# A change to a kernel

A Trainium2 kernel in Tile. Each change is traced through the code before it is run; then its result is given, and at the end why.

## The inputs

From the reference program:

~~~python
D_MODEL = 1024
BATCH = 1
SEQ = 512
DEPTH = 2
N_MIXERS = 2
RMS_EPS = 1e-6
GM_CHUNK = 128
GM_WIDTH = 2 * D_MODEL
GM_GROUPS = 8
GM_GROUP_DIM = GM_WIDTH // GM_GROUPS
RET_QK_DIM = 256
RET_HEADS = D_MODEL // RET_QK_DIM
RET_V_DIM = 2 * D_MODEL // RET_HEADS
RET_CHUNK = 128
ROPE_BASE = 10000.0
D_FF = 4 * D_MODEL
N_A = (DEPTH + 1) // 2
N_B = DEPTH // 2
kernel_name = "hybrid_gmlp_retention_trunk"
_drawn_inputs = setup_inputs
def setup_inputs(seed: int = 0) -> dict:
    key = jax.random.key(seed)
    ks = jax.random.split(key, 16)
    f32 = jnp.float32
    nrm = lambda k, shape, scale: jax.random.normal(k, shape, f32) * scale
    return {
        "x": nrm(ks[0], (BATCH, SEQ, D_MODEL), 1.0),
        "norm_mix_g": 1.0 + nrm(ks[1], (DEPTH, D_MODEL), 0.02),
        "norm_ffn_g": 1.0 + nrm(ks[2], (DEPTH, D_MODEL), 0.02),
        "a_w_in": nrm(ks[3], (N_A, D_MODEL, 2 * GM_WIDTH), D_MODEL ** -0.5),
        "a_b_in": nrm(ks[4], (N_A, 2 * GM_WIDTH), 0.02),
        "a_v_norm_g": 1.0 + nrm(ks[5], (N_A, GM_WIDTH), 0.02),
        "a_w_s": nrm(ks[6], (N_A, GM_GROUPS, GM_CHUNK, GM_CHUNK), GM_CHUNK ** -0.5),
        "a_b_s": 1.0 + nrm(ks[7], (N_A, GM_GROUPS, GM_CHUNK), 0.02),
        "a_w_out": nrm(ks[8], (N_A, GM_WIDTH, D_MODEL), GM_WIDTH ** -0.5),
        "b_w_in": nrm(ks[9], (N_B, D_MODEL, 2 * RET_HEADS * (RET_QK_DIM + RET_V_DIM)), D_MODEL ** -0.5),
        "b_head_norm_g": 1.0 + nrm(ks[10], (N_B, RET_HEADS * RET_V_DIM), 0.02),
        "b_w_out": nrm(ks[11], (N_B, RET_HEADS * RET_V_DIM, D_MODEL), (RET_HEADS * RET_V_DIM) ** -0.5),
        "mlp_w1": nrm(ks[12], (DEPTH, D_MODEL, D_FF), D_MODEL ** -0.5),
        "mlp_w2": nrm(ks[13], (DEPTH, D_FF, D_MODEL), D_FF ** -0.5),
        "final_norm_g": 1.0 + nrm(ks[14], (D_MODEL,), 0.02),
    }
def setup_inputs(seed=0):
    import zlib
    import numpy as np
    out = dict(_drawn_inputs(seed))
    spreads = {}
    factors = {'a_b_in': 2.947,
     'a_v_norm_g': 16.573,
     'a_b_s': 18.127,
     'b_head_norm_g': 147.601,
     'final_norm_g': 23.462,
     'norm_ffn_g': 4.578}
    for name, (base, spread) in spreads.items():
        noise = np.random.default_rng([zlib.crc32(name.encode()), seed]).standard_normal(out[name].shape)
        drawn = base * np.exp(spread * noise) if base else spread * noise
        out[name] = __import__('jax').numpy.asarray(drawn.astype(out[name].dtype))
    for name, factor in factors.items():
        out[name] = (out[name] * factor).astype(out[name].dtype)
    return out
~~~

## The kernel

This version passes the check below. Parts that the changes do not touch are left out, as marked.

~~~python
from contextlib import ExitStack
import numpy as np
import concourse.bass as bass
import concourse.tile as tile
from concourse import mybir
from concourse.masks import make_identity
from concourse._compat import with_exitstack
F32 = mybir.dt.float32
F32R = mybir.dt.float32r
I32 = mybir.dt.int32
AF = mybir.ActivationFunctionType
ALU = mybir.AluOpType
PSUM = bass.MemoryType.PSUM
P = 128
T = 512
D = 1024
KD = D // P
# ... lines 18 to 20 left out
H = 4
DK = 256
DV = 512
# ... lines 24 to 27 left out
        self.adds, self.over, self.next, self.slot, self.split, self.uses = adds, over, None, None, 0, 0
# ... lines 29 to 34 left out
    def __init__(self, raw, view, shape, raws=(), make=None, over=None):
# ... lines 36 to 38 left out
def pieces_f(w, rows, cols):
    out = []
    for c in range(cols[0], cols[1], 256):
        raw = Raw(w[rows[0] : rows[1], c : c + 256].rearrange("(k p) n -> p k n", p=P))
        for i in range(2):
            out.append(Piece(raw, (slice(None), slice(None), slice(i * P, (i + 1) * P)), [P, 8, P]))
    return out
def pieces_t(w, rows, cols, parts=1):
    out = []
    for r in range(rows[0], rows[1], 512):
        raw = Raw(w[r : r + 512, cols[0] : cols[1]].rearrange("(k p) n -> p k n", p=P), parts)
        for i in range(2):
            out.append(Piece(raw, (slice(None), slice(2 * i, 2 * i + 2), slice(None)), [P, 2, 512]))
    return out
def pieces_o(w, rows, cols):
    out = []
    for c in range(cols[0], cols[1], 512):
        raw = Raw(w[rows[0] : rows[1], c : c + 512].rearrange("(k p) n -> p k n", p=P))
        for i in range(2):
            out.append(Piece(raw, (slice(None), slice(None), slice(i * 256, (i + 1) * 256)), [P, 4, 256]))
    return out
@with_exitstack
def trunk(ctx, tc, x, norm_mix_g, norm_ffn_g, a_w_in, a_b_in, a_v_norm_g, a_w_s, a_b_s, a_w_out,
          b_w_in, b_head_norm_g, b_w_out, mlp_w1, mlp_w2, final_norm_g, trig, decay, out):
    nc = tc.nc
    ctx.enter_context(tc.manual_schedule())
    keep = ctx.enter_context(tc.tile_pool(name="keep", bufs=1))
    wts = ctx.enter_context(tc.tile_pool(name="wts", bufs=3))
    bigp = ctx.enter_context(tc.tile_pool(name="bigp", bufs=17))
    work = ctx.enter_context(tc.tile_pool(name="work", bufs=2))
    psum = ctx.enter_context(tc.tile_pool(name="psum", bufs=6, space=PSUM))
# ... lines 70 to 73 left out
    def tmp(name, tag, bufs=2):
        return work.tile([P, T], F32, tag=tag, name=name, bufs=bufs)
    def zt(name):
        return tmp(name, "z", 4)
    def acc(name):
        return psum.tile([P, 512], F32, tag="acc", name=name, bufs=6)
    def mis(name):
        return psum.tile([P, 512], F32, tag="mis", name=name, bufs=2)
    def f32(ap):
        return ap.bitcast(F32)
# ... lines 84 to 88 left out
    wide = keep.tile([P, D], F32, name="wide")
    rbc, r2bc = wide[:, 0:T], wide[:, T:D]
# ... lines 91 to 100 left out
    xT2 = [big([P, 4, T], F32, f"xT{b}") for b in range(2)]
    xT = [xT2[k // 4][:, k % 4, :] for k in range(KD)]
    hH, hL = [None] * KD, [None] * KD
# ... lines 104 to 117 left out
    nc.scalar.copy(out=onesr, in_=rows)
    MIX, FFN, VG, HG, BU = 0, 16, 32, 48, 64
# ... lines 120 to 127 left out
    def place(r):
        a, shape, name = raws.index(r), [P] + list(r.src.shape[1:]), f"raw{raws.index(r)}"
# ... lines 130 to 132 left out
        if used.count("own") < 2:
            r.slot = "own"
            return wts.tile(shape, F32, tag="raw", name=name, bufs=2)
# ... lines 136 to 140 left out
    def load_raws():
        while pos["raw"] < len(raws):
# ... lines 143 to 152 left out
            while r.done < r.parts:
                load_part(r)
            if hold is not None:
                hold.append(r)
# ... lines 157 to 164 left out
        held, hold = hold, None
        for r in held:
            add_up(r)
    def prep_tiles(i):
        p = order[i]
        p.hi = wts.tile(p.shape, F32R, tag="wH", name=f"wH{i}", bufs=4)
        p.lo = wts.tile(p.shape, F32R, tag="wL", name=f"wL{i}", bufs=3)
    def prep(upto, low=None):
        low = upto if low is None else low
        while pos["piece"] < min(upto, len(order)):
# ... lines 175 to 177 left out
            while any(raws.index(r) >= pos["raw"] for r in p.raws):
# ... lines 179 to 183 left out
            nc.scalar.copy(out=p.hi, in_=p.src)
            pos["piece"] += 1
        lower(low)
    def lower(low):
        while pos["low"] < min(low, len(order)):
# ... lines 189 to 194 left out
    def launch(g):
        if next(g, "end") != "end":
            pending.append(g)
    def advance():
        for g in list(pending):
            if next(g, "end") == "end":
                pending.remove(g)
    def flush():
        while pending:
# ... lines 204 to 207 left out
    def step(fn, *ps):
        for p in ps:
            order.append(p)
            for r in p.raws:
                if r not in raws:
                    r.extra = may["extra"]
                    raws.append(r)
            for r in p.raws:
                r.uses += 1
        steps.append((fn, ps))
    def do(fn):
        step(lambda: fn())
    def mm3(ps, ah, al, bh, bl, start, stop, resumed=False):
# ... lines 221 to 226 left out
    def fresh_h(k):
        if k % 4 == 0:
            for h, n in ((hH, "hH"), (hL, "hL")):
                t = big([P, 4, T], F32R, f"{n}{k}")
                h[k : k + 4] = [t[:, i, :] for i in range(4)]
    def norm_split(k, gcol):
        fresh_h(k)
        g = gT[:, gcol + k : gcol + k + 1]
        nc.vector.tensor_scalar_mul(hH[k], xT[k], g)
        nc.vector.scalar_tensor_tensor(out=hL[k], in0=xT[k], scalar=g, in1=f32(hH[k]), op0=ALU.mult, op1=ALU.subtract)
    def squares(k, gcol):
        if k == 0:
            state["ssq"] = tmp(f"ssq{gcol}", "ssq", 1)
            nc.scalar.activation(state["ssq"], xT[k], AF.Square)
        else:
            sq = tmp(f"sq{gcol}_{k}", "sq")
            nc.scalar.activation(sq, xT[k], AF.Square)
# ... lines 244 to 251 left out
    def split(src, name, low=nc.vector):
        tag = "uz" if src.shape[1] == T else "small"
        hi, lo = [work.tile(list(src.shape), F32R, tag=tag, name=f"{name}_{i}", bufs=2) for i in range(2)]
        nc.scalar.copy(out=hi, in_=src)
        low.tensor_tensor(out=lo, in0=src, in1=f32(hi), op=ALU.subtract)
        return hi, lo
    def stats(ssq, dst, scale, name, power=mhalf):
        hi, lo = split(ssq, f"st_{name}", nc.gpsimd)
        yield
        ps = mis(f"st_{name}")
        nc.tensor.matmul(ps, lhsT=onesr, rhs=hi, start=True, stop=False)
        nc.tensor.matmul(ps, lhsT=onesr, rhs=lo, start=False, stop=True)
        own = tmp(f"own_{name}", "uz")
        a = work.tile([P, NT], F32, tag="ms", name=f"ms_{name}", bufs=2)
        nc.vector.tensor_tensor(out=by_token(own), in0=by_token(ps), in1=diag_mask, op=ALU.mult)
        nc.vector.tensor_reduce(out=a, in_=by_token(own), op=ALU.add, axis=mybir.AxisListType.X)
        nc.vector.tensor_scalar(out=a, in0=a, scalar1=scale, scalar2=EPS, op0=ALU.mult, op1=ALU.add)
        nc.gpsimd.tensor_tensor(out=dst, in0=a, in1=power[:, 0:NT], op=ALU.pow)
        yield
    def by_half(v):
        return v.rearrange("p (n j) -> p n j", j=64)
    def wide_stats(ssq, dst, scale, name):
        hi, lo = split(ssq, f"st_{name}", nc.gpsimd)
        yield
        ps = mis(f"st_{name}")
        nc.tensor.matmul(ps, lhsT=onesr, rhs=hi, start=True, stop=False)
        nc.tensor.matmul(ps, lhsT=onesr, rhs=lo, start=False, stop=True)
        own = tmp(f"own_{name}", "uz")
        a, r = [work.tile([P, 8], F32, tag=t, name=f"{t}_{name}", bufs=1) for t in ("wa", "wr")]
        mask = two.unsqueeze(1).broadcast_to([P, 8, 64])
        nc.vector.tensor_tensor(out=by_half(own), in0=by_half(ps), in1=mask, op=ALU.mult)
        nc.vector.tensor_reduce(out=a, in_=by_half(own), op=ALU.add, axis=mybir.AxisListType.X)
        nc.vector.tensor_scalar(out=a, in0=a, scalar1=scale, scalar2=EPS, op0=ALU.mult, op1=ALU.add)
        rsqrt(r, a, 8)
        yield
        part = work.tile([P, 8], F32R, tag="wp", name=f"wp_{name}", bufs=1)
        nc.scalar.copy(out=part, in_=r)
        nc.vector.tensor_sub(out=part[64:P, :], in0=r[64:P, :], in1=f32(part[64:P, :]))
        dg = work.tile([P, T], F32R, tag="uz", name=f"dg_{name}", bufs=2)
        nc.vector.tensor_tensor(out=by_half(dg), in0=mask, in1=f32(part).unsqueeze(2).broadcast_to([P, 8, 64]), op=ALU.mult)
        yield
        ps = mis(f"bc_{name}")
        nc.tensor.matmul(ps, lhsT=onesr, rhs=dg, start=True, stop=True)
        nc.scalar.copy(out=dst, in_=ps)
    def spread(src, dst, name):
        d = []
        for part in split(src, f"sp_{name}"):
            dg = work.tile([P, T], F32R, tag="uz", name=f"dg{len(d)}_{name}", bufs=2)
            nc.vector.tensor_tensor(out=by_token(dg), in0=diag_mask, in1=over_tokens(f32(part)), op=ALU.mult)
            d.append(dg)
        yield
        ps = mis(f"bc_{name}")
        nc.tensor.matmul(ps, lhsT=onesr, rhs=d[0], start=True, stop=False)
        nc.tensor.matmul(ps, lhsT=onesr, rhs=d[1], start=False, stop=True)
        nc.scalar.copy(out=dst, in_=ps)
    def norm(name):
        yield from stats(state["ssq"], r4, 1.0 / D, name)
        yield from spread(r4, rbc, name)
    def norm_squares(name):
        yield from stats(state["ssq"], r2s[:, 0, :], 1.0 / D, name, mone)
        nc.vector.tensor_scalar(out=r2s[:, 1, :], in0=r2s[:, 0, :], scalar1=-1.0, scalar2=0.0, op0=ALU.mult, op1=ALU.add)
    def mm_f(p, ps, bH, bL, ks, last):
        for k in ks:
            mm3(ps, p.hi[:, k, :], p.lo[:, k, :], bH[k], bL[k], k == 0, k == last)
    def mm_o(p, t, ps, bH, bL):
        ts = slice(t * P, (t + 1) * P)
        for k in range(4):
            mm3(ps, p.hi[:, k, ts], p.lo[:, k, ts], bH[:, k, :], bL[:, k, :], k == 0, k == 3)
    def feat(p, bufs, evac, name, behind=None, bank=acc, first=False):
        def run(p):
            ps = bank(name)
            mm_f(p, ps, *bufs(), range(8), 7)
            advance()
            refill()
            if first:
                launch(evac(ps))
            if behind:
                behind()
# ... lines 330 to 340 stand in the diff
            refill()
            if behind:
                behind()
            launch(evacs[0](pa))
            launch(evacs[1](pb))
        step(run, p, q)
    def tokens(plist, bufs, evac, name, behind=None, last=None, banks=(acc,) * 4):
        accs = {}
        behind = behind or {}
        def one(i):
            def run(p):
                if i == 0:
                    for n in range(NT):
                        accs[n] = banks[n](f"{name}_{n}")
                aH, aL = bufs()
                for n in range(NT):
                    s = slice(n * P, (n + 1) * P)
                    for k in range(2):
                        kk = 2 * i + k
                        mm3(accs[n], aH[kk][:, s], aL[kk][:, s], p.hi[:, k, :], p.lo[:, k, :], kk == 0, kk == 7)
                advance()
                refill()
                if i in behind:
                    behind[i]()
                if i == 3:
                    for n in range(NT):
                        launch(evac(n, accs[n]))
            return run
        for i, p in enumerate(plist[:2] if last else plist):
            step(one(i), p)
        if last:
            step(lambda *ps: last(bufs, accs, evac, *ps), *plist[2:])
    def hs():
        return hH, hL
    fresh = set()
    def seven(w, row, col, a, dst, name, plan=range(7), behind={}, after={}, last=None, apart=False, scaled=False, swap=False):
        def part(i, j):
            r, c = row + 512 * i, col + 512 * (1 - j if swap else j)
# ... lines 379 to 384 left out
        parts, banks = {}, {}
        BANK = "acbacda" if apart else "acbacaa"
        FIRST = (0, 1, 2, 5) if apart else (0, 1, 2)
        OUT = [[((0, 0), ALU.add)], [((1, 1), ALU.add)], [((0, 0), ALU.add)], [((0, 1), ALU.subtract)], [((0, 1), ALU.add)],
               [((1, 1), ALU.subtract)], [((1, 0), ALU.add)]]
        if apart:
            OUT[3].append(((1, 1), ALU.subtract))
            OUT[5].append(((1, 0), ALU.add))
        def add_to(m, n, t, op, bank):
            m, n = 2 * m + t, 1 - n if swap else n
            v, sign = dst[n][:, m, :], op == ALU.subtract
# ... lines 396 to 398 left out
            elif scaled:
                nc.vector.scalar_tensor_tensor(out=v, in0=bank, scalar=r2s[:, int(sign), m : m + 1], in1=v, op0=ALU.mult, op1=ALU.add)
            else:
                nc.vector.tensor_tensor(out=v, in0=v, in1=bank, op=op)
        def one(s, i):
            then = dict(zip(plan, plan[1:])).get(s)
            def run(p):
                bk = BANK[s]
                if i == 0 and s in FIRST:
                    banks[bk] = [acc(f"sm{name}{bk}{t}") for t in range(2)]
                for t in range(2):
                    for k in range(2):
                        kk = 2 * i + k
                        mm3(banks[bk][t], *parts[s](kk, t), p.hi[:, k, :], p.lo[:, k, :], s in FIRST and kk == 0, kk == 3, True)
                advance()
                refill()
                if i == 0 and then is not None:
                    form(then)
                if (s, i) in behind:
                    behind[s, i]()
                if i == 1:
                    for (m, n), op in OUT[s]:
                        for t in range(2):
                            add_to(m, n, t, op, banks[bk][t])
                        fresh.discard((1 - n if swap else n, m))
                    if s in after:
                        after[s]()
            return run
        def ending(p, q):
            (m, n), op = OUT[plan[-1]][0]
            for t in range(2):
                bk = banks[BANK[plan[-1]]][t]
                for kk in range(4):
                    r = (p, q)[kk // 2]
                    mm3(bk, *parts[plan[-1]](kk, t), r.hi[:, kk % 2, :], r.lo[:, kk % 2, :], False, kk == 3, True)
                add_to(m, n, t, op, bk)
                last(t)
        def form(s):
            if s not in parts:
                parts[s] = a(s)
        turns = [lambda s=s: [step(one(s, i), pl[s][i]) for i in range(2)] for s in plan]
        if last:
            turns[-1] = lambda: step(ending, *pl[plan[-1]])
        return t1, form, turns
    lo_t, hi_t = slice(0, T // 2), slice(T // 2, T)
    def half(v):
        return v.rearrange("p (k t) -> p k t", t=T // 2)
    def side_split(sp):
        return lambda k, t: tuple(sp[:, j, k, t * P : (t + 1) * P] for j in range(2))
    def side_acts(b, name):
        sums = {}
# ... lines 450 to 457 stand in the diff
            elif s == 3:
                nc.vector.tensor_sub(out=sums["s", c], in0=sums["s", c], in1=block(0, lo_t, c))
            elif s == 4:
                nc.vector.tensor_add(out=sums["s", c], in0=sums["s", c], in1=block(1, lo_t, c))
            else:
                sums["d", c] = half(tmp(f"sd{name}{c}", "sq"))
                nc.vector.tensor_sub(out=sums["d", c], in0=block(0, lo_t, c), in1=block(0, hi_t, c))
                return sums["d", c]
            return sums["s", c]
# ... lines 467 to 472 stand in the diff
            for c in range(2):
                hi, lo = (sp[:, j, 2 * c : 2 * c + 2, :] for j in range(2))
                nc.vector.tensor_sub(out=lo, in0=vs[c], in1=f32(hi))
            return side_split(sp)
        return make
    def side_h(gcol, name):
        sums = {}
        def g(k):
            return gT[:, gcol + k : gcol + k + 1]
        def scaled(c, k0, ts):
            t = half(sums["all"][:, 2 + c, :])
            for i in range(2):
                k = k0 + 2 * c + i
                nc.scalar.activation(t[:, i, :], xT[k][:, ts], AF.Copy, scale=g(k))
            return t
        def combine(out, c, k0, ts, t):
            for i in range(2):
                k = k0 + 2 * c + i
                nc.vector.scalar_tensor_tensor(out=out[:, i, :], in0=xT[k][:, ts], scalar=g(k), in1=t[:, i, :], op0=ALU.mult, op1=ALU.subtract)
        def make(s):
            if s in (0, 2, 6):
                k0, t0 = ((0, 0), None, (4, 0), None, None, None, (4, 2))[s]
                return lambda k, t: tuple(v[k0 + k][:, (t0 + t) * P : (t0 + t + 1) * P] for v in (hH, hL))
            sp = big([P, 2, 4, T // 2], F32R, f"sp{name}{s}")
            if s == 1:
                sums["all"] = big([P, 4, T], F32, f"sa{name}")
            vs = []
            for c in range(2):
                if s in (1, 5):
                    t = scaled(c, *((4, hi_t) if s == 1 else (0, hi_t)))
                if s == 5:
                    v = t
                    combine(v, c, 0, lo_t, v)
                else:
                    v = half(sums["all"][:, c, :])
                    if s == 1:
                        combine(v, c, 0, hi_t, t)
                    else:
                        combine(v, c, 0 if s == 3 else 4, lo_t, v)
                nc.scalar.activation(sp[:, 0, 2 * c : 2 * c + 2, :], v, AF.Copy, scale=-1.0 if s == 3 else 1.0)
                vs.append(v)
            for c in range(2):
                hi, lo = (sp[:, j, 2 * c : 2 * c + 2, :] for j in range(2))
                if s == 3:
                    nc.vector.scalar_tensor_tensor(out=lo, in0=vs[c], scalar=-1.0, in1=f32(hi), op0=ALU.mult, op1=ALU.subtract)
                else:
                    nc.vector.tensor_sub(out=lo, in0=vs[c], in1=f32(hi))
            return side_split(sp)
# ... lines 521 to 535 left out
    def columns(src, lo, hi):
        n = hi - lo
        ps = mis(f"g_t{lo}")
        nc.tensor.transpose(ps[:, 0:n], src[0:n, :], ident[0:n, 0:n])
        nc.vector.tensor_copy(gT[:, lo:hi], ps[:, 0:n])
    def x_chunk(k, first=None):
        ps = (mis, acc)[k // 2 % 2](f"xt{k}")
        for n in range(NT):
            nc.tensor.transpose(ps[:, n * P : (n + 1) * P], xr2[k // 4][:, k // 2 % 2, n, (k % 2) * P : (k % 2 + 1) * P], ident)
        if first:
# ... lines 546 to 548 left out
            nc.vector.tensor_scalar_mul(hH[k], ps, g)
            first[1]()
            nc.vector.scalar_tensor_tensor(out=hL[k], in0=ps, scalar=g, in1=f32(hH[k]), op0=ALU.mult, op1=ALU.subtract)
            nc.scalar.copy(out=xT[k], in_=ps)
        else:
            nc.scalar.copy(out=xT[k], in_=ps)
            norm_split(k, MIX)
    def ws_prep():
        w = bx["ws"]
        for i in range(2):
            ps = mis(f"wst{i}")
            for g in range(4):
                nc.tensor.transpose(ps[:, g * P : (g + 1) * P], w[:, 0, 4 * i + g, :], ident)
            nc.scalar.copy(out=w[:, 1, 4 * i : 4 * i + 4, :], in_=ps.rearrange("p (g t) -> p g t", t=P))
# ... lines 563 to 565 left out
    def evac_v(j):
        def ev(n, ps):
# ... lines 568 to 570 left out
            nc.vector.scalar_tensor_tensor(out=z, in0=ps, scalar=r4[:, n : n + 1], in1=bx[j], op0=ALU.mult, op1=ALU.add)
            nc.scalar.activation(v, z, AF.Gelu_apprx_tanh)
            for _ in range(2 + n if j == 0 else 0):
                yield
            nc.scalar.activation(z, v, AF.Square, accum_out=ssqv[:, n, j : j + 1])
        return ev
    def evac_part(j, ns):
        for n in ns:
            z, v = zt(f"vz{j}_{n}"), v_raw[j][:, n, :]
            nc.vector.scalar_tensor_tensor(out=v, in0=v, scalar=r4[:, n : n + 1], in1=bx[j], op0=ALU.mult, op1=ALU.add)
            nc.scalar.activation(v, v, AF.Gelu_apprx_tanh)
            nc.scalar.activation(z, v, AF.Square, accum_out=ssqv[:, n, j : j + 1])
    def v_stats():
        s = work.tile([P, NT], F32, tag="ms", name="ssv", bufs=2)
        a = work.tile([P, NT], F32, tag="ms2", name="msv", bufs=1)
        nc.vector.tensor_reduce(out=s, in_=ssqv, op=ALU.add, axis=mybir.AxisListType.X)
        nc.vector.tensor_scalar(out=a, in0=s, scalar1=1.0 / GW, scalar2=EPS, op0=ALU.mult, op1=ALU.add)
# ... lines 588 to 593 left out
    def evac_u(f):
        def ev(ps):
# ... lines 596 to 598 left out
            while "rbc" not in state:
                yield
# ... lines 601 to 604 left out
    def gate(f):
        j, c, g = f // 4, f % 4, f // 2
        ps = mis(f"sg{f}")
        for n in range(NT):
            nc.tensor.matmul(ps[:, n * P : (n + 1) * P], lhsT=v_raw[j][:, n, c * P : (c + 1) * P], rhs=bx["ws"][:, 1, g, :], start=True, stop=True)
        def gen():
# ... lines 611 to 614 left out
            nc.vector.scalar_tensor_tensor(
# ... lines 616 to 619 left out
                op0=ALU.mult,
                op1=ALU.add,
            )
            nc.gpsimd.tensor_tensor(out=s, in0=s, in1=gu[j][:, c, :], op=ALU.mult)
            yield
            nc.scalar.copy(out=yH[j][:, c, :], in_=s)
            yield
            nc.vector.tensor_sub(out=yL[j][:, c, :], in0=s, in1=f32(yH[j][:, c, :]))
        launch(gen())
    def evac_x(gcol=None, scaled=False):
        def ev(i, ps):
            if scaled:
                t = tmp(f"xs{i}", "uz")
                nc.vector.tensor_mul(t, ps, r2bc)
                nc.vector.tensor_add(xT[i], xT[i], t)
            else:
                nc.vector.tensor_add(xT[i], xT[i], ps)
# ... lines 637 to 639 left out
    def out_piece(p, i, h, name, gcol=None, between=None, behind=None, act=None, bank=acc, scaled=False):
        ev = evac_x(gcol, scaled)
        hi, lo = act or (yH, yL)
        def run(p):
            for t in range(2):
                ps = bank(f"{name}{h}_{i}{t}")
                mm_o(p, t, ps, hi[h], lo[h])
                if t == 1:
                    advance()
                    refill()
                    if behind:
                        behind()
                elif between:
                    between()
                ev(2 * i + t, ps)
        step(run, p)
    def nxt(g, times=1):
        return lambda: [next(g, None) for _ in range(times)]
    nrm = norm("mix0")
    vl = [pieces_t(win, (0, D), (GW + 512 * j, GW + 512 * (j + 1)), parts=4 if j == 0 else 1) for j in range(4)]
# ... lines 660 to 666 left out
    def first_chunk(k):
        p = order[0]
        x_chunk(k, [lambda: nc.scalar.copy(out=p.hi[:, k, :], in_=p.raws[0].tile[:, k, :]),
                    lambda: nc.vector.tensor_sub(out=p.lo[:, k, :], in0=p.raws[0].tile[:, k, :], in1=f32(p.hi[:, k, :]))])
    def v0(i):
        def run(p):
            if i == 0:
                for n in range(NT):
                    accs0[n] = acc(f"v0_{n}")
            if i in (1, 2):
                two_chunks(i)
            for k in range(2):
# ... lines 679 to 689 left out
                for j, (h, w) in enumerate(((hH, wh), (hH, wl), (hL, wh))):
# ... lines 691 to 707 left out
    ul = [pieces_f(win, (0, D), (512 * j, 512 * (j + 1))) for j in range(4)]
    ol = [pieces_o(a_w_out[0], (512 * j, 512 * (j + 1)), (0, D)) for j in range(4)]
    def U(j, i, f=None, behind=None, bank=acc):
        feat(ul[j][i], hs, evac_u(4 * j + i), f"u{j}_{i}", (lambda: gate(f)) if f is not None else behind, bank)
    def O(j, i, f=None):
        out_piece(ol[j][i], i, j, "o", FFN if j == 3 else None, behind=(lambda: gate(f)) if f is not None else None)
# ... lines 714 to 716 left out
    def begin_v01():
        fresh.update((n, m) for n in range(2) for m in range(2))
# ... lines 719 to 728 left out
    tw, form_w, wprod = seven(win, 0, GW + 512, side_h(MIX, "w"), vq, "w", (0, 2, 1, 3, 4, 5, 6), {
# ... lines 730 to 733 left out
    do(begin_v01)
    i = j = 0
    for what in "puupupuupupupup":
        if what == "p":
            wprod[j]()
            if j == 0:
                raws.append(tw)
            j += 1
        else:
            U(i // 4, i % 4, behind={0: rbc_ready, 1: side_ahead, 5: lambda: load_bias(3, r2bc)}.get(i), bank=mis if i in (0, 2) else acc)
            i += 1
    tokens(vl[3], hs, evac_v(3), "v3", {0: lambda: evac_part(1, (2, 3)), 1: ws_prep})
    may["extra"] = False
    do(lambda: (extra.clear(), advance()))
    U(2, 0)
    do(v_stats)
# ... lines 750 to 754 left out
    do(lambda: v_scale(1))
    U(3, 2, 4)
    U(3, 3, 5)
    for i in range(4):
        O(0, i, 6 + i)
        if i == 0:
            do(lambda: v_scale(2))
    for i in range(4):
        O(1, i, 10 + i)
        if i == 0:
            do(lambda: v_scale(3))
    for i in range(4):
        O(2, i, 14 + i if i < 2 else None)
    do(flush)
    for i in range(4):
        O(3, i)
    may["extra"] = True
    aH, aL, aF, tok = {}, {}, {}, {}
    def evac_n(l, q, i):
        def ev(ps):
            b = 2 * q + i // 4
            if i % 4 == 0:
                aF[b] = big([P, 4, T], F32, f"aF{l}{q}_{i}")
            a = aF[b][:, i % 4, :]
            nc.scalar.activation(a, ps, AF.Relu)
            nc.scalar.activation(a, a, AF.Square)
            return iter(())
        return ev
    def dense(l, hooks):
        pl = pieces_f(mlp_w1[l], (0, D), (0, 1024))
        do(lambda: extra.append(big([P, 2048], F32, f"more{l}")))
        feat_late(pl[0], pl[1], hs, (evac_n(l, 0, 0), evac_n(l, 0, 1)), f"up{l}0", 7)
        for i in range(2, 8):
            feat(pl[i], hs, evac_n(l, 0, i), f"up{l}0_{i}", hooks.get(i))
        for q in range(2):
            pl = pieces_f(mlp_w1[l], (0, D), (1024 * (q + 1), 1024 * (q + 2)))
            _, form, products = seven(mlp_w2[l], 1024 * q, 0, side_acts(2 * q, f"{l}{q}"), tok, f"{l}{q}", scaled=True)
            do(lambda f=form: f(0))
            i = j = 0
            for what in "upupupupupupupu":
                if what == "p":
                    products[j]()
                    j += 1
# ... lines 798 to 811 stand in the diff
        for what in "upupuupuupuuppPpPPPPPP":
            if what == "u":
                feat(pl[i], hs, evac_n(l, 3, i), f"up{l}3_{i}", ahead.get(i), mis)
                i += 1
                if i == 5:
                    raws.append(t3)
                if i == 8:
                    more()
            else:
                left[what].pop(0)()
    nrm_f0 = norm_squares("ffn0")
    def tok0():
# ... lines 824 to 829 stand in the diff
            nc.tensor.transpose(ps[:, n * P : (n + 1) * P], tok[i // 4][:, n, (i % 4) * P : (i % 4 + 1) * P], ident)
        nc.vector.tensor_add(xT[i], xT[i], ps)
# ... lines 832 to 839 stand in the diff
    QW, KW, VW, GWT = 0, H * DK, 2 * H * DK, 2 * H * DK + H * DV
    vF, hooks = {}, {}
    t1, form_v, vprod = seven(bw, 0, VW, side_h(MIX + 8, "v"), vF, "v", (0, 2, 1, 3, 4, 5, 6), hooks)
    def more0():
# ... lines 844 to 850 stand in the diff
    def load_b():
        tab["t"] = big([P, 4, T], F32, "tab")
        tab["raw"] = [zt(f"trg{i}") for i in range(2)]
        for i in range(2):
            nc.sync.dma_start(out=tab["raw"][i], in_=trig[:, i, :])
        load_decay(0)
    def load_decay(h):
        nc.sync.dma_start(out=tab["t"][:, 2:4, :], in_=decay[:, h : h + 2, :])
    def trig_scaled():
        for i in range(2):
            nc.vector.tensor_mul(tab["t"][:, i, :], tab["raw"][i], rbc)
    def split_v(h, ns):
        if 0 in ns:
            vv[h] = [big([P, NT, DV], F32R, f"vv{n}{h}") for n in "HL"]
        for n in ns:
            hi, lo, v = vv[h][0][:, n, :], vv[h][1][:, n, :], vF[h][:, n, :]
            nc.scalar.activation(hi, v, AF.Copy, scale=r4[:, n : n + 1])
            nc.vector.scalar_tensor_tensor(out=lo, in0=v, scalar=r4[:, n : n + 1], in1=f32(hi), op0=ALU.mult, op1=ALU.subtract)
    def rope(h, which, pa, pb):
        cos, sin = tab["t"][:, 0, :], tab["t"][:, 1, :]
        if which == 0:
            qk[h] = (big([P, 4, T], F32R, f"qkH{h}"), big([P, 4, T], F32R, f"qkL{h}"))
        while "tab" not in state:
            yield
        m = [zt(f"m{h}{which}{i}") for i in range(4)]
        nc.vector.tensor_mul(m[0], pa, cos)
        nc.vector.tensor_mul(m[3], pa, sin)
        nc.vector.tensor_mul(m[1], pb, sin)
        nc.vector.tensor_mul(m[2], pb, cos)
# ... lines 880 to 887 stand in the diff
            nc.vector.tensor_sub(out=lo, in0=mm, in1=f32(hi))
    def qk_pieces(h, behind, banks=acc):
        out = []
        for which in range(2):
            c0 = (QW, KW)[which] + h * DK
            pl = pieces_f(bw, (0, D), (c0, c0 + DK))
            got = []
            def evac(ps, which=which, got=got):
                got.append(ps)
                return rope(h, which, *got) if len(got) == 2 else iter(())
            for i in range(2):
                n = 2 * which + i
                out.append(lambda p=pl[i], evac=evac, n=n, bank=(acc, banks)[which]: feat(p, hs, evac, f"qk{h}{n}", behind.get(n), bank, h > 0))
        return out
    def qk_unit(h, behind={}):
        for p in qk_pieces(h, behind):
            p()
    def evac_vv(h):
        def ev(n, ps):
            if n == 0:
                vv[h] = (big([P, NT, DV], F32R, f"vvH{h}"), big([P, NT, DV], F32R, f"vvL{h}"))
            hi, lo = vv[h][0][:, n, :], vv[h][1][:, n, :]
            nc.scalar.activation(hi, ps, AF.Copy, scale=r4[:, n : n + 1])
            nc.vector.scalar_tensor_tensor(out=lo, in0=ps, scalar=r4[:, n : n + 1], in1=f32(hi), op0=ALU.mult, op1=ALU.subtract)
            return iter(())
        return ev
    def scores(h, j):
        if j == 0:
            pp[h] = (big([P, 1280], F32R, f"pH{h}"), big([P, 1280], F32R, f"pL{h}"))
        qh, ql = qk[h]
        n = T - j * P
        ps = mis(f"sc{h}{j}")
        js, iss = slice(j * P, (j + 1) * P), slice(j * P, T)
        for d in range(2):
            mm3(ps[:, :n], qh[:, 2 + d, js], ql[:, 2 + d, js], qh[:, d, iss], ql[:, d, iss], d == 0, d == 1)
        def gen():
# ... lines 924 to 926 left out
            nc.scalar.copy(out=hi, in_=pm[:, :n])
            yield
            nc.vector.tensor_sub(out=lo, in0=pm[:, :n], in1=f32(hi))
        launch(gen())
    def av(h, c):
# ... lines 932 to 935 left out
        ps = mis(f"av{h}{c}")
# ... lines 937 to 940 left out
        def gen():
# ... lines 942 to 950 left out
            if h < 3:
                nc.vector.scalar_tensor_tensor(out=o, in0=ps, scalar=gain, in1=o, op0=ALU.mult, op1=ALU.mult)
                return
            nc.scalar.activation(o, ps, AF.Copy, scale=gain)
            yield
            yield
            nc.vector.tensor_mul(o, o, gt[h][:, c, :])
        launch(gen())
    def head_norm(h):
        yield from wide_stats(state["ssqh"], r2bc, 1.0 / DV, f"h{h}")
    def make_y(h, cs):
# ... lines 962 to 964 left out
        def gen():
            for c in cs:
                nc.vector.tensor_mul(oo[h][:, c, :], oo[h][:, c, :], r2bc)
                nc.scalar.copy(out=yH[h][:, c, :], in_=oo[h][:, c, :])
# ... lines 969 to 971 left out
            yield
        launch(gen())
    def evac_g(h, c):
        def ev(ps):
# ... lines 976 to 979 left out
            nc.scalar.activation(gt[h][:, c, :], z, AF.Silu)
            return iter(())
        return ev
    def v_unit(h, behind=None):
        tokens(pieces_t(bw, (0, D), (VW + h * DV, VW + (h + 1) * DV)), hs, evac_vv(h), f"vv{h}", behind)
    def g_pieces(h, behind={}, banks=(acc,) * 4):
        pl = pieces_f(bw, (0, D), (GWT + h * DV, GWT + (h + 1) * DV))
        return [lambda i=i: feat(pl[i], hs, evac_g(h, i), f"g{h}_{i}", behind.get(i), banks[i]) for i in range(4)]
    def g_unit(h, behind):
        for p in g_pieces(h, behind):
            p()
    def o_unit(h, gcol=None, behind=None):
        behind = behind or {}
        pl = pieces_o(b_w_out[0], (h * DV, (h + 1) * DV), (0, D))
        for i in range(4):
            out_piece(pl[i], i, h, "ro", gcol, between=behind.get((i, 0)), behind=behind.get(i))
    def each(fn, h):
        return {i: (lambda i=i: fn(h, i)) for i in range(4)}
    def finish_head(h):
        g = head_norm(h)
        return {0: nxt(g, 3), (2, 0): nxt(g), 2: lambda: make_y(h, (0, 1)), 3: lambda: make_y(h, (2, 3))}
    def both(*fns):
        return lambda: [f() for f in fns]
    def with_scores(h, of):
        hn, sc = head_norm(of), each(scores, h)
        fin = {0: nxt(hn), 1: nxt(hn, 2), 2: both(nxt(hn), lambda: make_y(of, (0, 1))), 3: lambda: make_y(of, (2, 3))}
        return {i: both(sc[i], fin[i]) for i in range(4)}
    def begin_values():
        extra.extend(big([P, 2048], F32, f"morev{i}") for i in range(2))
        fresh.update((n, m) for n in range(2) for m in range(2))
        for n in range(2):
            vF[n] = big([P, NT, DV], F32, f"vF{n}")
        load_b()
        form_v(0)
    def norm_ready():
# ... lines 1015 to 1026 stand in the diff
    sc = each(scores, 0)
    qk_unit(1, {0: both(sc[0], lambda: split_v(0, range(4))), 1: sc[1], 2: sc[2], 3: sc[3]})
    g_unit(1, each(av, 0))
    vs = with_scores(1, 0)
    v_unit(2, {0: vs[0], 1: both(vs[1], lambda: split_v(1, (0, 1))), 2: both(lambda: split_v(1, (2, 3)), vs[2]), 3: vs[3]})
    do(lambda: load_decay(2))
    g_unit(2, each(av, 1))
    o_unit(0, behind=finish_head(1))
    qk_unit(2)
    o_unit(1, behind=each(scores, 2))
    qk_unit(3, each(av, 2))
    v_unit(3, with_scores(3, 2))
    g_unit(3, each(av, 3))
    o_unit(2, behind=finish_head(3))
    o_unit(H - 1, gcol=FFN + 8)
    may["extra"] = True
    def to_tokens(c, n):
        if n == 0:
            tok[c] = big([P, NT, 512], F32, f"xtok{c}")
        ps = mis(f"tt{c}{n}")
        for k in range(4):
            nc.tensor.transpose(ps[:, k * P : (k + 1) * P], xT[4 * c + k][:, n * P : (n + 1) * P], ident)
        nc.scalar.copy(out=tok[c][:, n, :], in_=ps)
    nrm_f1 = norm_squares("ffn1")
    def half_done(n, c):
        xv = tok[c][:, n, :]
        nc.scalar.activation(tmp(f"fsq{c}{n}", "sq"), xv, AF.Square, accum_out=ssf[:, n, c : c + 1])
        nc.vector.tensor_scalar(out=ms0[:, n : n + 1], in0=ssf[:, n, c : c + 1], scalar1=1.0 / D, scalar2=EPS, op0=ALU.mult, op1=ALU.add)
        nc.gpsimd.tensor_tensor(out=xv, in0=xv, in1=wide[:, 512 * c : 512 * (c + 1)], op=ALU.mult)
    fin = {}
    def total(n, c):
        nc.scalar.activation(tmp(f"fsq{c}{n}", "sq"), tok[c][:, n, :], AF.Square, accum_out=ssf[:, n, c : c + 1])
    def root(n, c):
        a, y = [work.tile([P, 1], F32, tag=f"f{i}", name=f"f{i}_{n}", bufs=2) for i in "ay"]
        nc.vector.scalar_tensor_tensor(out=a, in0=ssf[:, n, c : c + 1], scalar=1.0 / D, in1=ms0[:, n : n + 1], op0=ALU.mult, op1=ALU.add)
        rsqrt(y, a, 1)
        fin[n] = y
    def way_out(n, c):
        for i in (0, 1) if c is None else (c, 1 - c):
            cols, o = slice(512 * i, 512 * (i + 1)), zt(f"out{i}{n}")
            if i == c:
                nc.vector.scalar_tensor_tensor(out=o, in0=tok[i][:, n, :], scalar=fin[n], in1=wide[:, cols], op0=ALU.mult, op1=ALU.mult)
            else:
                nc.scalar.activation(o, tok[i][:, n, :], AF.Copy, scale=fin[n])
            (nc.sync if i == c or c is None else nc.scalar).dma_start(out=out[0, n * P : (n + 1) * P, cols], in_=o)
    def first_out():
        prep(len(order))
        for n in (0, 1):
            total(n, 1)
        for n in (0, 1):
            nc.gpsimd.tensor_tensor(out=tok[1][:, n, :], in0=tok[1][:, n, :], in1=wide[:, 512:D], op=ALU.mult)
        for n in (0, 1):
            root(n, 1)
        for n in (0, 1):
            way_out(n, None)
    def last_out(t):
        total(2 + t, 0)
        if t == 1:
            way_out(2, 0)
        root(2 + t, 0)
        if t == 1:
            way_out(3, 0)
    tt = {2: [(0, 0), (0, 1)], 3: [(0, 2)], 4: [(0, 3)], 5: [(1, 0)], 6: [(1, 1)], 7: [(1, 2), (1, 3)]}
    norms = {2: nxt(nrm_f1), 3: nxt(nrm_f1), 4: nxt(nrm_f1)}
    def behind_up0(i):
        for a in tt[i]:
            to_tokens(*a)
        if i in norms:
            norms[i]()
    def load_gain():
        nc.sync.dma_start(out=wide, in_=final_norm_g.partition_broadcast(P))
    dense(1, {i: (lambda i=i: behind_up0(i)) for i in tt})
    def more1():
        do(load_gain)
        do(lambda: extra.append(big([P, 2048], F32, "more12")))
    dense_end(1, {
# ... lines 1103 to 1109 stand in the diff
        load_part(raws[0])
    load_x(1)
    load_part(raws[0])
    load_part(raws[0])
    load_x(2)
    load_raws()
    load_x(3)
    for i in range(1, 5):
        nc.sync.dma_start(out=rows[(i - 1) * 16 : i * 16, :], in_=vecs[i])
    load_a()
    load_ahead()
    def warm_up(n):
        warm = mis("warm")
        for _ in range(n):
            nc.tensor.matmul(warm[:, 0:P], lhsT=ident, rhs=ident, start=True, stop=True)
    warm_up(5)
    columns(rows2, 0, 16)
    prep_tiles(0)
    first_chunk(0)
    warm_up(2)
    pos["piece"] = pos["low"] = raws[0].split = 1
    for fn, ps in steps:
        pos["done"] += len(ps)
        fn(*ps)
        refill()
    flush()
_INS = ["x", "norm_mix_g", "norm_ffn_g", "a_w_in", "a_b_in", "a_v_norm_g", "a_w_s", "a_b_s", "a_w_out",
        "b_w_in", "b_head_norm_g", "b_w_out", "mlp_w1", "mlp_w2", "final_norm_g"]
_OUTS = [((1, T, D), "float32")]
def _tables():
    f = np.float32
    lin = np.arange(DK // 2, dtype=f) * f(1.0 / (DK // 2 - 1))
    lin[-1] = 1.0
    inv = f(1.0) / np.power(10000.0, lin.astype(np.float64)).astype(f)
    ang = (np.arange(T, dtype=f)[:, None] * inv[None, :]).astype(np.float64)
# ... lines 1145 to 1148 left out
    dec = (dec * DK**-0.5).astype(f).transpose(1, 0, 2)
    return np.ascontiguousarray(trig), np.ascontiguousarray(dec)
def kernel(**inputs):
# ... lines 1152 to 1158 left out
    for name, a in given:
        a = np.ascontiguousarray(a)
        arrays[f"in_{name}_dram"] = a
        args.append(nc.dram_tensor(f"in_{name}_dram", a.shape, mybir.dt.from_np(a.dtype), kind="ExternalInput").ap())
    for i, (shape, dtype) in enumerate(_OUTS):
        dt = mybir.dt.from_np(np.dtype(dtype))
        args.append(nc.dram_tensor(f"out_{i}_dram", shape, dt, kind="ExternalOutput").ap())
# ... lines 1166 to 1170 left out
~~~

## The check

Each version is built for the chip and then run in the instruction-level simulator with its race detector on. The run must end, and the outputs must be finite and agree with the reference within bounds. A version can fail by a data race, a semaphore race, a deadlock, NaN or inf, wrong values, a read of memory that it has not written, or a refusal by the build. The simulator fills memory that was never written with NaN and refuses most reads of bytes that still belong to an earlier tile. Tile gives a tile its slot at its first write; tiles of one tag take their slots in the order in which the code first writes them, while other ready work may be reordered; a deadlock over slots is found when the kernel is built. The race detector takes semaphore waits and drains, with what follows from them, as order. Queue order serves between TensorE's matmuls and transposes, except in the row-tile case below; on another engine it does not order a compute instruction's write after an earlier compute instruction's read, whatever the distance. It also counts as data races, when nothing orders them, two engines on one PSUM bank and 32-partition quadrant, reads included; two matmuls from different row tiles of one tiling mode into one bank and quadrant; and two Pool instructions in which different Q7 cores both read or both write the same 16 partitions, the cores being counted from each operand's start partition. A wait on an engine's compute instruction covers its earlier compute instructions. Most reads of SBUF or PSUM bytes last written under another tensor's name are refused, padding included.

## Change 1, to the kernel above

~~~diff
--- before.py
+++ after.py
@@ -330,11 +330,13 @@
             if not first:
                 launch(evac(ps))
         step(run, p)
-    def feat_late(p, q, bufs, evacs, name, cut, behind=None):
+    def feat_late(p, q, bufs, evacs, name, cut, behind=None, between=None):
         def run(p, q):
             pa, pb = acc(f"{name}a"), acc(f"{name}b")
             flush()
             for ks in (range(cut), range(cut, 8)):
+                if between and ks[0]:
+                    between()
                 for r, ps in ((p, pa), (q, pb)):
                     mm_f(r, ps, *bufs(), ks, 7)
             advance()
@@ -450,8 +452,6 @@
         def block(h, ts, c):
             return aF[b + h][:, 2 * c : 2 * c + 2, ts]
         def src(s, c):
-            if s in (0, 2, 6):
-                return block(*((0, lo_t), None, (1, lo_t), None, None, None, (1, hi_t))[s], c)
             if s == 1:
                 sums["s", c] = half(tmp(f"sa{name}{c}", "uz"))
                 nc.vector.tensor_sub(out=sums["s", c], in0=block(0, hi_t, c), in1=block(1, hi_t, c))
@@ -467,6 +467,12 @@
         def make(s):
             sp = big([P, 2, 4, T // 2], F32R, f"sp{name}{s}")
             vs = []
+            if s in (0, 2, 6):
+                h, ts = {0: (0, lo_t), 2: (1, lo_t), 6: (1, hi_t)}[s]
+                v = aF[b + h][:, :, ts]
+                nc.scalar.copy(out=sp[:, 0], in_=v)
+                nc.vector.tensor_sub(out=sp[:, 1], in0=v, in1=f32(sp[:, 0]))
+                return side_split(sp)
             for c in range(2):
                 vs.append(src(s, c))
                 nc.scalar.copy(out=sp[:, 0, 2 * c : 2 * c + 2, :], in_=vs[c])
@@ -798,14 +804,17 @@
                 else:
                     feat(pl[i], hs, evac_n(l, q + 1, i), f"up{l}{q + 1}_{i}", bank=mis)
                     i += 1
-    def dense_end(l, after3, last, more, swap=False, late={}):
+    def dense_end(l, after3, last, more, swap=False, hooked={}):
         pl = pieces_f(mlp_w1[l], (0, D), (3072, 4096))
         hooks2, hooks3 = {}, {}
         _, form2, prod2 = seven(mlp_w2[l], 2048, 0, side_acts(4, f"{l}2"), tok, f"{l}2", (0, 1, 2, 3, 5, 4, 6), hooks2, scaled=True)
-        t3, form3, prod3 = seven(mlp_w2[l], 3072, 0, side_acts(6, f"{l}3"), tok, f"{l}3", (1, 0, 2, 3, 4, 5, 6), hooks3, after3, last, True, True, swap)
+        plan = (1, 0, 2, 3, 4, 5, 6) if last else (0, 1, 3, 2, 5, 4, 6)
+        t3, form3, prod3 = seven(mlp_w2[l], 3072, 0, side_acts(6, f"{l}3"), tok, f"{l}3", plan, hooks3, after3, last, bool(last), True, swap)
         ahead = {5: lambda: form3(0), 6: lambda: form2(4), 7: lambda: form3(5)}
         hooks2.update({(5, 0): lambda: form3(1), (6, 0): lambda: form3(3)})
-        hooks3.update({(1, 0): lambda: form3(2), (0, 0): lambda: form3(4), (3, 0): lambda: form3(6), **late})
+        hooks3.update({(1, 0): lambda: form3(2), (0, 0): lambda: form3(4), (3, 0): lambda: form3(6)} if last else
+                      {(0, 0): lambda: form3(2), (1, 0): lambda: form3(4), (3, 0): lambda: form3(6)})
+        hooks3.update(hooked)
         do(lambda: form2(0))
         i = 0
         left = {"p": list(prod2), "P": list(prod3)}
@@ -824,6 +833,7 @@
         for c in range(2):
             tok[c] = big([P, NT, 512], F32, f"ytok{c}")
         fresh.update((n, m) for n in range(2) for m in range(2))
+    late = []
     def back(i):
         ps = mis(f"yt{i}")
         for n in range(NT):
@@ -832,8 +842,12 @@
         fresh_h(i)
         g = gT[:, MIX + 8 + i : MIX + 9 + i]
         nc.scalar.activation(hH[i], xT[i], AF.Copy, scale=g)
-        nc.vector.scalar_tensor_tensor(out=hL[i], in0=xT[i], scalar=g, in1=f32(hH[i]), op0=ALU.mult, op1=ALU.subtract)
         squares(i, MIX + 8)
+        back_low()
+        late.append(lambda: nc.vector.scalar_tensor_tensor(out=hL[i], in0=xT[i], scalar=g, in1=f32(hH[i]), op0=ALU.mult, op1=ALU.subtract))
+    def back_low():
+        while late:
+            late.pop()()
     do(tok0)
     dense(0, {2: nxt(nrm_f0), 3: nxt(nrm_f0), 4: nxt(nrm_f0)})
     bw = b_w_in[0]
@@ -844,7 +858,7 @@
         do(lambda: extra.append(big([P, 2048], F32, "more02")))
     dense_end(0, {}, None, more0, True, {(6, 0): lambda: [back(i) for i in (0, 1)]})
     do(lambda: extra.clear())
-    do(lambda: [back(i) for i in (2, 3)])
+    do(lambda: [back(i) for i in (2, 3)] + [back_low()])
     nrm1 = norm("mix1")
     tab, qk, vv, pp, oo, gt = {}, {}, {}, {}, {}, {}
     POFF = [0, 512, 896, 1152]
@@ -880,8 +894,6 @@
         nc.gpsimd.tensor_tensor(out=m[0], in0=m[0], in1=m[1], op=ALU.subtract)
         nc.gpsimd.tensor_tensor(out=m[2], in0=m[2], in1=m[3], op=ALU.add)
         yield
-        if h == 0:
-            yield
         for i, mm in ((0, m[0]), (1, m[2])):
             hi, lo = qk[h][0][:, 2 * which + i, :], qk[h][1][:, 2 * which + i, :]
             nc.scalar.copy(out=hi, in_=mm)
@@ -1015,12 +1027,18 @@
         next(nrm1, None)
         trig_scaled()
         state["tab"] = True
-    hooks.update({(0, 0): lambda: [back(i) for i in (4, 5)], (0, 1): lambda: [back(i) for i in (6, 7)],
-                  (2, 1): nxt(nrm1), (1, 0): norm_ready})
+    hooks.update({(0, 1): lambda: [back(i) for i in (4, 5)], (2, 0): nxt(nrm1), (2, 1): nxt(nrm1), (1, 0): norm_ready})
     do(begin_values)
-    turns = qk_pieces(0, {0: nxt(nrm1, 2)}, mis) + g_pieces(0, banks=(acc, mis) * 2)
-    left = {"v": list(vprod), "t": turns}
-    for what in "vvttvtvtvttvtvt":
+    qs = pieces_f(bw, (0, D), (QW, QW + DK))
+    got0 = []
+    def evac_q(ps):
+        got0.append(ps)
+        return rope(0, 0, *got0) if len(got0) == 2 else iter(())
+    turns = qk_pieces(0, {}, mis)[2:] + g_pieces(0, banks=(acc, mis) * 2)
+    left = {"v": vprod[1:], "t": turns}
+    vprod[0]()
+    feat_late(qs[0], qs[1], hs, (evac_q, evac_q), "qk0", 4, between=(lambda: [back(i) for i in (6, 7)] + [back_low()]), behind=nxt(nrm1))
+    for what in "vtvtvtvtvtvt":
         left[what].pop(0)()
     may["extra"] = False
     do(lambda: extra.clear())
@@ -1103,7 +1121,7 @@
         2: lambda: [half_done(n, 0) for n in (0, 1)],
         4: lambda: prep(len(order), len(order) - 1),
         5: lambda: [half_done(n, 1) for n in (2, 3)],
-    }, last_out, more1, late={(5, 0): first_out})
+    }, last_out, more1, hooked={(5, 0): first_out})
     for h in range(2):
         load_x(0, h)
         raws[0].tile = raws[0].tile or place(raws[0])
~~~

### Trace

1. The hunks, in order.
- `feat_late`: new hook `between`, called before the second k range; touches the `acc` banks `pa`, `pb`.
- `side_acts`: for s in (0, 2, 6) the two half copies become one copy of `aF[b + h][:, :, ts]` into `sp[:, 0]` and one subtraction into `sp[:, 1]`.
- `dense_end`: the layer without `last` gets plan (0,1,3,2,5,4,6), `apart=False` and new form hooks; `late` becomes `hooked`.
- `back`: the `hL[i]` write is deferred through the list `late` and `back_low`.
- `do(... + [back_low()])` after back(2), back(3).
- `rope`: the extra yield for h == 0 goes.
- Value phase: back(4..7), the steps of `nrm1`, the q pieces through `feat_late`, and the order `vtvtvtvtvtvt`. Tags `acc`, `mis`, `z`, `uz` and the 17 `bigp` slots.
- Last call: keyword renamed.

2. `side_acts`. `sp` is [P,2,4,256], so `sp[:, 0]` is [P,4,256] and `v` is also [P,4,256]. The indices match the removed table: 0→(0,lo), 2→(1,lo), 6→(1,hi). Is all of aF[6] written at `5: lambda: form3(0)`? `feat` runs `behind` before launching its own evac, so at i=5 the evacs 0 to 4 have been emitted; aF[6] needs 0 to 3. Closed. The subtraction has two SBUF inputs, both starting at partition 0.

3. Plan (0,1,3,2,5,4,6) with BANK "acbacaa": a carries s0, s3, s5, s6; c carries s1, s4; b carries s2. FIRST is (0,1,2), so s0, s1, s2 start their banks, and s3 and s5 follow s0 while s4 follows s1. Evacuations: s0→(0,0)+, s1→(1,1)+, s3→(0,1)−, s2→(0,0)+, s5→(1,1)−, s4→(0,1)+, s6→(1,0)+. Bank a holds s0+s3 at the (0,1) subtraction and s0+s3+s5 at the (1,1) subtraction. That is the content under `prod2`'s plan 0,1,2,3,5,4,6, where s2 lies in another bank and only moves past s3. The sums agree.

4. Are all parts formed in time, and `sums["s"]` in the order 1, 3, 4? The word `upupuupuupuuppPpPPPPPP` has 8 u, 7 p and 7 P. p5 is s=5 and runs form3(1); P1 (s=0) hooks form3(2); p7 is s=6 and runs form3(3); P2 (s=1) forms 3 again without effect and hooks form3(4); P3 (s=3) hooks form3(6). form3(0) and form3(5) came at u6 and u8. Correction on the order: `form(then)` at P1 is form3(1), already done, so 1, 3, 4 stands. The two `uz` tiles live from p5 to P2, with no other `uz` user printed between.

5. `acc` slots: `prod2` holds a, c, b = 6. At P1 the new a pair is needed while the old a pair lives to p7. b was evacuated at s2 (p3), so two slots are free. P2's c pair comes after p6 and p7. P4 takes b. Never more than 6; bank d is gone for this layer.

6. `back(0)`, `back(1)` at (6,0) read all of tok[0]. With `swap`, tok[0] receives the pairs (·,1): s1, s5, s3, s4. The last, s4, is evacuated in its i=1 step just before s6. s6 writes (1,0), which is tok[1]. Closed. form3(6) comes one product earlier: live `big` tiles there are xT 2, tok 2, aF 2, sp3,2,5,4,6 = 11, plus extras; at p5 the count was about 12 plus extras, so there is no new peak.
The weight pieces and their `over` rule (lines 379 to 384) are left out, so whether the order s3 before s2 suits them cannot be read.

7. Deferred hL. back(0) appends hL[0]; back(1) calls `back_low`, emits it, appends hL[1]; and so on. `i` and `g` are local to each call, so the closure is sound. hL[3] is flushed by `[back_low()]` before `begin_values`; vprod[0] reads hL[0..3] after that. The (0,1) hook runs back(4), back(5); hL[5] stays pending. Could a matmul read hL[5] first? `feat_late` with cut 4 reads k = 0..3, then `between` runs back(6), which emits hL[5], back(7) emits hL[6], and `back_low()` emits hL[7]. Only then k = 4..7. vprod[1] (s=2, k0=4) follows. Closed. xT[i] does not change in between.

8. The norm. `norm` yields after the stats split, after r4, and after the diagonals; a fourth `next` writes rbc. New calls: `behind` of `feat_late`, (2,0), (2,1), then `norm_ready`, whose first line is `next(nrm1, None)`. Four in all, the first after squares(7). `trig_scaled` therefore reads a written rbc. The dg tiles in `uz` are held from (2,1) to (1,0), with no other `uz` allocation printed in that gap.

9. Does `flush()` in `feat_late` spin on a rope awaiting "tab"? It runs before rope(0,0) is launched. Closed. rope(0,0) yields until (1,0) sets the state. At (1,1) `advance` emits the four `z` products; at k1's `advance` it emits hi and lo and ends. rope(0,1) is launched after k1's matmuls and takes four `z` slots whose readers are all emitted. With the old extra yield, those readers would come later in the code; its removal fits this tighter order. The raw trig tiles in `z` were read in `norm_ready`.

10. PSUM in the value phase. acc: a 2, pa and pb 2, b 2 = 6 during s2; b is evacuated at (2,1), so c takes its slots at (1,0). pa and pb go at (1,1), before g0 needs an `acc`. mis: k0 holds one from its step until rope(0,1); norm_ready's bank takes the other and is copied out at once; k1 then takes it. The transposes of back(6), back(7) use `mis` before k0. In pa and pb the start is at k=0 only, and the transposes write other banks, so the pause keeps the `has_written` bits: the Trainium skill's PSUM page confines clearing to one bank and quadrant.

11. `big` slots. Now g0 precedes s4 where it followed. At (4,0), form(5), counting no weight tile but morev: xT 2, hH/hL 4, morev 2, tab 1, vF 2, qk 2, gt 1 (its allocation is among left-out lines), sa 1, sp4 1, sp5 1 = 17. The pool has 17. tok[1] ended with back(7), and sp3 with s3. At g0 itself the count on the same terms is 16. Counted so, it fits with nothing over; one further hidden holder would make sp5 wait on sp4, whose second half comes after. Earlier points: with tok[1] live at back(4) there is no qk, gt, sa or sp yet.

12. Names: `dense_end(0, ..., True, {...})` passes `hooked` by position and the last call by keyword. `late` in `trunk` is now only the list. `qk_pieces(0, {}, mis)[2:]` leaves the k pieces. v has 6 and t has 2+4 = 6; the word has 6 of each.

13. Weighing. No printed line gives a wrong order of data. The riskiest new access is the read of hL[4..7] in the second half of `feat_late`, closed by `[back(i) for i in (6, 7)] + [back_low()]` before k = 4. The remaining risk is the fill of the 17 `big` slots and the hidden weight-sum order. The forecast is a pass, with deadlock as the likeliest alternative.

Verdict before the run: it passes the check (chance of passing: 77 in 100).

### Result

The version passed the check.

## Why change 1 passed

A near version deadlocked:

~~~text
DeadlockException: Deadlock detected!
Tile raw82_4914 (needed by I-4915, InstDMACopy from kernel.py::126) is waiting for a slot of tag 'raw' of pool 'wts' (bufs=2); all of that tag's slots are held by raw77_4726, raw78_4728.
Tile m011_4825 (needed by I-4830, InstTensorTensor from kernel.py::892) is waiting for a slot of tag 'z' of pool 'work' (bufs=4); all of that tag's slots are held by m000_4778, m002_4780, m010_4824, m013_4827.
If the tiles on a line above must be live at the same time, raise bufs= for their tag or give some of them another tag.
  line 1186, in kernel: with _tile.TileContext(nc) as tc:
~~~

From that version to this one:

~~~diff
--- before.py
+++ after.py
@@ -895,6 +895,4 @@
         nc.gpsimd.tensor_tensor(out=m[2], in0=m[2], in1=m[3], op=ALU.add)
         yield
-        if h == 0:
-            yield
         for i, mm in ((0, m[0]), (1, m[2])):
             hi, lo = qk[h][0][:, 2 * which + i, :], qk[h][1][:, 2 * which + i, :]
~~~

The place that decides is the `z` tag, four slots, around `rope`. In the new order `vtvtvtvtvtvt`, s1 is followed at once by k1. `norm_ready` sets `state["tab"]` at (1,0). The `advance()` at (1,1) then emits the four products of `rope(0, 0)` and the two Pool instructions.

k1's `feat` calls `advance()` before it launches its evacuation. With the yield gone, that `advance()` emits the copies and subtractions that read `m[0]` and `m[2]`. Only then does `rope(0, 1)` write its own four tiles.

The near version kept `if h == 0:` with its `yield`. There k1's `advance()` stops at the second yield, and `rope(0, 1)` starts first. `m[1]` and `m[3]` of the first rope are free, `m000` and `m002` are not. The new `m010` and `m013` take the two free slots and `m011` waits, which is what the message prints. The readers that would free `m000` and `m002` come later in the code. The `raw82` line is likely a consequence.

In the kernel before the change the same yield was harmless: `vvttvtvtvttvtvt` put k0 and s3 between s1 and k1, enough `advance()` calls to finish the first rope.

The rule, tiles of one tag first written in code order, comes from the check.

On a chip. No chip run of this version is shown, and a pass in the simulator leaves that open.

The trace in hindsight. The forecast was right. Step 9 decided it: it placed the readers of the first rope at k1's `advance` and said that the old yield would put them later, which the near version's message confirms.

Step 5 is false in "so two slots are free". P1 comes after p6, which is s4 and evacuates the c pair, so with b four `acc` slots are free. The conclusion stands.

Step 6 is false in two details. `back(0)` and `back(1)` read only columns 0 to 255 of `tok[0]`, in all four token blocks; they still need every evacuation into `tok[0]`, because each one writes whole rows of a block. At form3(6) the tile `aF[6]` has already had its last read, in form3(3) at p7, so the count there is 10 plus extras and not 11. Both conclusions stand.

The result settles two open doubts: the fill of the 17 `big` slots in step 11, which rested on a `gt` allocation among left-out lines, and the order of weight pieces in step 6, which rested on the left-out `over` lines. Neither deadlocks nor gives wrong values.

To carry over. When turns of a software-interleaved kernel are reordered, count the `advance()` calls between one generator's tile writes and the next generator's writes to the same tag. Under `tc.manual_schedule()`, as here, each `yield` between the first generator's writes and their last reader needs one such call in between, if the tag cannot hold the new tiles beside those still unread and that reader is on the engine that writes the new ones.
